# A change to a kernel

A Trainium2 kernel in raw Bass. Each change is traced through the code before it is run; then its result is given, and at the end why.

## The inputs

From the reference program:

~~~python
D_MODEL = 1024
BATCH = 1
SEQ = 512
DEPTH = 2
CHUNK = 64
Q_BLOCK = 128
N_BUCKETS = 32
MAX_DISTANCE = 128
EPS = 1e-6
A_HEADS = D_MODEL // 256
A_QK_DIM = 64
A_V_DIM = 2 * A_QK_DIM
A_WIDTH = A_HEADS * A_V_DIM
CONV_CH = D_MODEL // 2
CONV_WIDTH = 31
EVEN_IN = 3 * A_WIDTH + 2 * CONV_CH
GLA_HEADS = 4
GLA_KEY = D_MODEL // 2
GLA_VAL = D_MODEL
GLA_DK = GLA_KEY // GLA_HEADS
GLA_DV = GLA_VAL // GLA_HEADS
GATE_RANK = 16
GATE_TAU = 16.0
ODD_IN = 2 * GLA_KEY + 2 * GLA_VAL + GATE_RANK
PEER_HEADS = 8
N_KEYS = 128
N_EXPERTS = N_KEYS * N_KEYS
PEER_TOPK = 16
PEER_KEY_DIM = 256
PEER_HALF = PEER_KEY_DIM // 2
TOKEN_BLOCK = 128
kernel_name = "hybrid_diffattn_conformer_gla_peer"
_drawn_inputs = setup_inputs
def setup_inputs(seed: int = 0) -> dict:
    key = jax.random.key(seed)
    ks = iter(jax.random.split(key, 32))
    f32 = jnp.float32
    n_even = (DEPTH + 1) // 2
    n_odd = DEPTH // 2
    def nrm(shape, scale):
        return jax.random.normal(next(ks), shape, f32) * scale
    def gain(shape):
        return 1.0 + nrm(shape, 0.02)
    return {
        "x": nrm((BATCH, SEQ, D_MODEL), 1.0),
        "rel_bias": nrm((N_BUCKETS, A_HEADS), 0.1),
        "ln_mix": gain((DEPTH, D_MODEL)),
        "ln_ffn": gain((DEPTH, D_MODEL)),
        "even_w_in": nrm((n_even, D_MODEL, EVEN_IN), D_MODEL ** -0.5),
        "lam_q1": nrm((n_even, A_QK_DIM), 0.1),
        "lam_k1": nrm((n_even, A_QK_DIM), 0.1),
        "lam_q2": nrm((n_even, A_QK_DIM), 0.1),
        "lam_k2": nrm((n_even, A_QK_DIM), 0.1),
        "subln_g": gain((n_even, A_V_DIM)),
        "conv_w": nrm((n_even, CONV_WIDTH, CONV_CH), CONV_WIDTH ** -0.5),
        "conv_b": nrm((n_even, CONV_CH), 0.02),
        "conv_ln_g": gain((n_even, CONV_CH)),
        "conv_ln_b": nrm((n_even, CONV_CH), 0.02),
        "even_w_out": nrm((n_even, A_WIDTH + CONV_CH, D_MODEL), (A_WIDTH + CONV_CH) ** -0.5),
        "odd_w_in": nrm((n_odd, D_MODEL, ODD_IN), D_MODEL ** -0.5),
        "w_gate2": nrm((n_odd, GATE_RANK, GLA_KEY), GATE_RANK ** -0.5),
        "b_gate2": nrm((n_odd, GLA_KEY), 0.1),
        "gla_norm_g": gain((n_odd, GLA_DV)),
        "odd_w_out": nrm((n_odd, GLA_VAL, D_MODEL), GLA_VAL ** -0.5),
        "peer_w_query": nrm((DEPTH, D_MODEL, PEER_HEADS * PEER_KEY_DIM), D_MODEL ** -0.5),
        "peer_sub_keys": nrm((DEPTH, PEER_HEADS, 2, N_KEYS, PEER_HALF), PEER_HALF ** -0.5),
        "peer_u": nrm((DEPTH, N_EXPERTS, D_MODEL), D_MODEL ** -0.5),
        "peer_v": nrm((DEPTH, N_EXPERTS, D_MODEL), 0.25),
        "ln_final": gain((D_MODEL,)),
    }
def setup_inputs(seed=0):
    import zlib
    import numpy as np
    out = dict(_drawn_inputs(seed))
    spreads = {}
    factors = {'lam_q1': 63.302,
     'conv_ln_g': 2.825,
     'conv_ln_b': 3.035,
     'gla_norm_g': 14.551,
     'ln_final': 8.117,
     'ln_ffn': 3.034,
     'subln_g': 2.951}
    for name, (base, spread) in spreads.items():
        noise = np.random.default_rng([zlib.crc32(name.encode()), seed]).standard_normal(out[name].shape)
        drawn = base * np.exp(spread * noise) if base else spread * noise
        out[name] = __import__('jax').numpy.asarray(drawn.astype(out[name].dtype))
    for name, factor in factors.items():
        out[name] = (out[name] * factor).astype(out[name].dtype)
    return out
~~~

## The kernel

This version passes the check below. Parts that the changes do not touch are left out, as marked.

~~~python
import math
from contextlib import ExitStack
import numpy as np
import concourse.bass as bass
from concourse import mybir
F32 = mybir.dt.float32
BF16 = mybir.dt.bfloat16
U32 = mybir.dt.uint32
F32R = mybir.dt.float32r
ALU = mybir.AluOpType
ACT = mybir.ActivationFunctionType
AX = mybir.AxisListType.X
P = 128
D = 1024
T = 512
KD = D // P
TT = T // P
EPS = 1e-6
HEADS = 4
DV = 128
QK = 64
CT = 4
TAPS = 31
# ... lines 24 to 35 left out
REL = 640
# ... lines 37 to 53 left out
C_GAIN = 0
C_SUBG = C_GAIN + 4 * KD
C_CONVW = C_SUBG + 1
C_CONVB = C_CONVW + CT * TAPS
# ... lines 58 to 61 left out
NCOL = C_LAM + 4
K_ID = 0
K_ONE = K_ID + P
# ... lines 65 to 68 left out
A_RAW = 0
# ... lines 70 to 77 left out
ARENA = A_RING + NBUF * D
def build(nc, x_d, cols_d, const_d, hot_d, relb_d, wmix_d, wz_d, wg2_d, wq_d, u_d, ur0_d, ur1_d, v0_d, v1_d,
# ... lines 80 to 86 left out
    with ExitStack() as ctx:
        def sb(name, shape, dt=F32):
            return ctx.enter_context(nc.sbuf_tensor(name, shape, dt))
        def sem(name):
            return ctx.enter_context(nc.semaphore(name))
        a0 = -(-nc.sbuf_base // 32) * 32
        arena = sb("arena", [P, ARENA])
        xnT = sb("xnT", [P, KD, T])
        xnh = sb("xnh", [P, KD, TD], BF16)
        xnl = sb("xnl", [P, KD, TD], BF16)
        def rounded(name, at, *shape):
            return nc.alloc_sbuf_tensor_at(name, [P, *shape], F32R, offset=a0 + 4 * at)
        x = sb("x_res", [P, TT, D])
        cols = sb("cols", [P, NCOL])
        const = sb("const", [P, NCONST])
        iota_2 = sb("iota_2", [P, P, 2], BF16)
# ... lines 103 to 109 stand in the diff
        std = sb("std", [P, TT])
        rstd = sb("rstd", [P, TT])
        lamp = sb("lamp", [QK, 2])
        lame = sb("lame", [P, 2])
        nlam = sb("nlam", [P, 1])
        subg = sb("subg", [P, 1])
        nmax = sb("nmax", [P, 16, 2])
        esum = sb("esum", [P, 16, 2])
        einv = sb("einv", [P, 16, 2])
        ratio = sb("ratio", [P, 16])
        hss = sb("hss", [P, 16])
        hstd = sb("hstd", [P, 16])
        hrstd = sb("hrstd", [P, 16])
        dcy = sb("dcy", [P, HEADS, NCH])
        ps = ctx.enter_context(nc.psum_tensor("ps", [P, 8, 512], F32))
        def view(at, *shape):
            n = int(np.prod(shape))
            v = arena[:, at:at + n]
            if len(shape) == 1:
                return v
            names = "abcde"[:len(shape)]
            return v.rearrange(f"p ({' '.join(names)}) -> p {' '.join(names)}", **dict(zip(names[1:], shape[1:])))
# ... lines 132 to 138 left out
        ones = const[:, K_ONE:K_ONE + P]
        raw = [view(A_RAW + 4096 * s, TPG, D) for s in range(2)]
        rawf = [view(A_RAW + 4096 * s, TPG * D) for s in range(2)]
        wblk = [view(A_RAW + 4096 * s, KD, 512) for s in range(2)]
# ... lines 143 to 152 left out
        m_qT = view(8192, HEADS, T)
        m_kT = view(10240, HEADS, T)
        m_v = view(12288, TT, 512)
        m_up = view(22528, CT, TAPS - 1 + T)
        m_y = view(24704, CT, T)
        m_cat = view(26752, KD, T)
        m_xs = view(26752, TT, D)
        m_bias = view(30848, HEADS, T)
        m_ao = view(32896, TT, 512)
        m_sig = view(32896, CT, T)
        m_sq = view(22528, CT, T)
        m_e = [view(at, 2, 512) for at in (34944, 35968, 38144)]
        m_pT = view(36992, 2, 512)
        m_tab = view(34944, REL)
        m_std = m_cat[:, 0]
# ... lines 168 to 173 stand in the diff
        g_g = view(16384, TT, D)
        g_z = view(20480, T)
        g_w2 = view(20992, T)
        g_junk = view(20480, DVG)
        g_tot = view(21504, T)
# ... lines 179 to 184 left out
        w_lo = [rounded(f"w_lo{s}", A_RAW + 4096 * s, KD, 512) for s in range(2)]
        w_hi = [rounded(f"w_hi{s}", 30208 + 4096 * s, KD, 512) for s in range(2)]
        x_hi = rounded("x_hi", ARENA, KD, T)
        x_lo = [rounded("x_lo0", ARENA + KD * T, 6, T), rounded("x_lo1", 38400, 2, T)]
        o_lo = rounded("o_lo", 12288, KD, T)
# ... lines 190 to 195 stand in the diff
        wq = qk_w[:, 0:KD * 2 * P].rearrange("p (k c) -> p k c", k=KD)
        sk = qk_w[:, KD * 2 * P:].rearrange("p (s n) -> p s n", s=2)
        o = A_X + 2304
        qT = view(o, 2, T)
# ... lines 200 to 239 left out
        cols_in = sem("cols_in")
# ... lines 241 to 251 left out
        w_in = [sem(f"w_in{s}") for s in range(2)]
        x_new = sem("x_new")
        x_half = sem("x_half")
        prep = sem("prep")
# ... lines 256 to 261 left out
        xt_high = sem("xt_high")
# ... lines 263 to 266 left out
        x_top = sem("x_top")
        q_high = sem("q_high")
# ... lines 269 to 274 stand in the diff
        p_free = sem("p_free")
        o_done = sem("o_done")
# ... lines 277 to 279 left out
        setup_mm = sem("setup_mm")
# ... lines 281 to 283 left out
        conv_done = sem("conv_done")
        st_done = sem("st_done")
        yc_ready = sem("yc_ready")
# ... lines 287 to 344 left out
        out_done = sem("out_done")
        block = ctx.enter_context(nc.Block())
        NB0, NB1 = 7, 9
        Z_BLOCK = NB0
        SPLIT0 = Z_BLOCK + 1
        U0 = 21
        ends = [4, 8, 12, 16, U0, None, None] + [U0 + n for n in (3, 9, 19, 23, 27, 31, 35)]
        used_at = [(p_done, n) for n in ends] + [(o_done, 12), (o_done, 16)]
        used_at[5:7] = [(o_done, 4), (o_done, 8)]
        def turn_bank(k, tt):
            if k == 2:
# ... lines 356 to 361 left out
        after = [1, 0]
        @block.sync
        def _(sp):
# ... lines 365 to 368 left out
            sp.dma_start(cols[:], cols_d).then_inc(cols_in, 16)
            x_load(1)
            sp.dma_start(relb[:], relb_d).then_inc(relb_in, 16)
            x_load(2)
            x_load(3)
            sp.dma_start(m_hot[0:32], hot_d).then_inc(hot_in, 16)
            def first_load():
                pairs = [w.rearrange("p k (a c) -> p (k a) c", c=2 * P) for w in (wblk[0], wmix_d[0])]
                sp.dma_start(pairs[0][:, :, 0:P], pairs[1][:, :, 0:P]).then_inc(w_first, 16)
                sp.dma_start(pairs[0][:, :, P:], pairs[1][:, :, P:]).then_inc(w_in[0], 16)
                sp.dma_start(const[:, K_IOTA:], const_d[:, K_IOTA:]).then_inc(rest_in, 16)
            def block_load(b):
# ... lines 381 to 383 left out
                sp.dma_start(wblk[b % 2], wmix_d[n]).then_inc(w_in[b % 2], 16)
            def peer_loads(L):
# ... lines 386 to 389 left out
                if L == 0:
                    sp.wait_ge(p_done, U0)
# ... lines 392 to 433 left out
            sp.dma_start(skew_d.rearrange("h (j i) r -> (h j) i r", i=HEADS), m_tab.unsqueeze(1).to_broadcast([P, HEADS, REL])).then_inc(tab_out, 16)
# ... lines 435 to 457 left out
            for dh in range(2):
                sp.wait_ge(xs_ready, 5 * TT + dh)
                at = slice(dh * 512, (dh + 1) * 512)
                sp.dma_start(out_d[(TT - 1) * P:, at], f_y[:, TT - 1, at]).then_inc(y_out, 16)
            sp.wait_ge(y_out, 16 * (TT + 1))
# ... lines 463 to 468 stand in the diff
                    pool.wait_ge(gat_free, n - NBUF + 1)
                if g < P and g % TOPK == 0:
# ... lines 471 to 479 left out
            pool.tensor_tensor(g_wz, g_wz, cols[:, C_GAIN + 2 * KD:C_GAIN + 3 * KD].unsqueeze(2).to_broadcast([P, KD, ZR]),
# ... lines 481 to 484 left out
        def _(act):
# ... lines 486 to 490 left out
            def norm_tile(k, tt):
# ... lines 492 to 497 left out
                act.activation(std[:, tt:tt + 1], ss[:, tt:tt + 1], ACT.Sqrt, bias=epsc[:], scale=1.0 / D).then_inc(norm_std, 1)
                if k % 2:
                    act.dma_start(x_keep[tt], x[:, tt]).then_inc(x_kept[tt], 16)
            def norm_low(k, tt):
                act.wait_ge(xt_done, 2 * (TT * k + tt) + 1)
                if k == 2:
                    act.activation(x_hi[:, 0:KD // 2, tt * P:(tt + 1) * P],
                                   ps[:, turn_bank(k, tt)].rearrange("p (k t) -> p k t", t=P), ACT.Copy).then_inc(xt_low, 1)
                    return
                for kd in range(KD // 2):
                    dst = xnT if k == 0 else x_hi
                    dst = xs[:, tt, kd * P:(kd + 1) * P] if k and tt else dst[:, kd, tt * P:(tt + 1) * P]
                    last = act.activation(dst, ps[:, turn_bank(k, tt), kd * P:(kd + 1) * P], ACT.Copy,
                                          scale=cols[:, C_GAIN + KD * k + kd:C_GAIN + KD * k + kd + 1])
                last.then_inc(xt_low, 1)
            unit = [0]
            def unit_out(dst, func=ACT.Copy, scale=1.0, rows=P):
                j = unit[0]
                unit[0] += 1
                act.wait_ge(p_done, j + 1)
                act.activation(dst, ps[0:rows, j % 2], func, scale=scale).then_inc(p_free, 1)
            def mixer0():
# ... lines 520 to 523 left out
                act.wait_ge(cols_in, 16)
# ... lines 525 to 530 left out
                    act.wait_ge(h_out[s], 16)
                    act.wait_ge(g_out[s], 16)
# ... lines 533 to 545 stand in the diff
                    for s in range(2):
                        act.activation(m_e[u % 3][:, s, 0:n], m_e[u % 3][:, s, 0:n], ACT.Exp, scale=-1.0,
                                       bias=nmax[:, u, s:s + 1], accum_out=esum[:, u, s:s + 1]).then_inc(e_ready, 1)
                def evac(u):
# ... lines 550 to 553 left out
                    act.activation(m_pT[:, u % 2, 0:n], ps[:, 6, 0:n], ACT.Copy).then_inc(pt_out, 1)
# ... lines 555 to 560 left out
                def heads_root(at):
                    act.drain()
                    act.activation(hstd[:, at], hss[:, at], ACT.Sqrt, bias=epsc[:], scale=1.0 / DV).then_inc(hstd_ready, 1)
# ... lines 564 to 589 stand in the diff
                    else:
                        exps(u + 1)
# ... lines 592 to 596 left out
                heads_root(slice(12, 16))
                for tt in range(TT):
                    act.wait_ge(tr_done, tt + 1)
                    act.activation(m_cat[:, 0:HEADS, tt * P:(tt + 1) * P], ps[:, 2 + tt].rearrange("p (h t) -> p h t", h=HEADS),
                                   ACT.Copy, scale=subg[:, 0:1]).then_inc(tr_free, 1)
            def weights_hi(b):
                act.wait_ge(w_in[b % 2], 16 * (b // 2 + 1 - b % 2))
                for kd in range(KD):
                    if b < SPLIT0 + 6:
                        gain = cols[:, C_GAIN + 2 * KD + kd:C_GAIN + 2 * KD + kd + 1]
                        act.activation(w_hi[b % 2][:, kd], wblk[b % 2][:, kd], ACT.Copy, scale=gain).then_inc(w_high, 1)
                    elif kd % 2:
                        at = slice(kd - 1, kd + 1)
                        act.activation(w_hi[b % 2][:, at], wblk[b % 2][:, at], ACT.Copy).then_inc(w_high, 2)
            def mixer1():
# ... lines 612 to 622 left out
                act.wait_ge(p_done, j + 1)
                act.wait_ge(pool_prep, 2)
                act.activation(g_z, ps[:, j % 2], ACT.Identity, bias=ident[:, RANK:RANK + 1]).then_inc(p_free, 1)
                unit_out(g_qT[:, 2], scale=float(P) ** -0.5)
                for tt in range(TT):
                    j = unit[0]
                    unit[0] += 1
                    act.wait_ge(p_done, j + 1)
                    act.activation(g_ab[:, tt], ps[:, j % 2], ACT.Copy).then_inc(p_free, 1)
# ... lines 632 to 646 left out
                act.wait_ge(p_done, j + 1)
# ... lines 648 to 650 left out
                last.then_inc(p_free, 1)
# ... lines 652 to 663 left out
                def heads_root(pair):
                    at = slice(2 * HEADS * pair, 2 * HEADS * (pair + 1))
                    act.activation(hstd[:, at], hss[:, at], ACT.Sqrt, bias=epsc[:], scale=1.0 / DVG).then_inc(hstd_ready, 1)
                def heads_out(tt):
                    act.wait_ge(tr_done, TT + tt + 1)
                    src = ps[:, turn_heads(tt) + 1].rearrange("p (a b t) -> p a b t", a=2, b=2)
                    dst = x_hi[:, KD // 2:KD, tt * P:(tt + 1) * P].rearrange("p (a b) t -> p a b t", b=2)
# ... lines 671 to 801 left out
        def _(dve):
# ... lines 803 to 811 left out
            def norm_high(k, tt):
# ... lines 813 to 817 left out
                for kd in range(KD // 2, KD):
                    at = (kd - KD // 2) * P
                    dst = xnT if k == 0 else x_hi
                    dst = xs[:, tt, kd * P:(kd + 1) * P] if k and tt else dst[:, kd, tt * P:(tt + 1) * P]
# ... lines 822 to 833 left out
            def weights_lo(b, first=0, count=KD):
                for kd in range(first, first + count):
                    if b < SPLIT0 + 6:
                        dve.wait_ge(w_high, KD * (b - SPLIT0) + kd + 1)
                        gain = cols[:, C_GAIN + 2 * KD + kd:C_GAIN + 2 * KD + kd + 1]
                        dve.scalar_tensor_tensor(w_lo[b % 2][:, kd], wblk[b % 2][:, kd], gain, w_hi[b % 2][:, kd].bitcast(F32),
                                                 ALU.mult, ALU.subtract).then_inc(w_low, 1)
                    elif kd % 2:
                        at = slice(kd - 1, kd + 1)
                        dve.wait_ge(w_high, KD * (b - SPLIT0) + kd + 1)
                        dve.tensor_tensor(w_lo[b % 2][:, at], wblk[b % 2][:, at], w_hi[b % 2][:, at].bitcast(F32),
                                          ALU.subtract).then_inc(w_low, 2)
            def query_rest(k, tt):
# ... lines 847 to 849 left out
                if tt:
                    src = xs[:, tt].rearrange("p (k t) -> p k t", t=P)
                    dve.tensor_copy(x_hi[:, :, at], src).then_inc(x_top, 1)
# ... lines 853 to 856 left out
                    dve.tensor_tensor(x_rest[:, tt], src, x_hi[:, :, at].bitcast(F32), ALU.subtract).then_inc(xt_rest, 1)
                    return
                dve.wait_ge(x_kept[tt], 16 * (k // 2 + 1))
                for kd in range(KD):
                    first = kd % (KD // 2) * P
# ... lines 862 to 865 left out
            def query_low(L, h):
                for p in range(2):
                    at = slice(4 * p, 4 * p + 4)
                    dve.wait_ge(q_high, 2 * (PH * L + h) + p + 1)
                    dve.tensor_tensor(wq_lo[:, at], wq[:, at], wq_hi[h][:, at].bitcast(F32), ALU.subtract).then_inc(q_low, 1)
            def split_tile(tt):
# ... lines 872 to 874 left out
                dve.tensor_tensor(xnl[:, :, at], src, xnh[:, :, at], ALU.subtract).then_inc(xn_split, 1)
# ... lines 876 to 881 left out
            def project_out(m):
                for step, (tt, dh) in enumerate(out_steps[m]):
# ... lines 884 to 887 left out
                    dve.tensor_tensor(xp, xp, ps[:, j % 2], ALU.add).then_inc(o_free, 1)
# ... lines 889 to 897 left out
            def mixer0():
                norm_tile(0, 0)
                dve.wait_ge(cols_in, 16)
                dve.tensor_tensor(lamp[:, 0:1], cols[0:QK, C_LAM:C_LAM + 1], cols[0:QK, C_LAM + 1:C_LAM + 2], ALU.mult)
                dve.tensor_tensor(lamp[:, 1:2], cols[0:QK, C_LAM + 2:C_LAM + 3], cols[0:QK, C_LAM + 3:C_LAM + 4], ALU.mult)
# ... lines 903 to 909 stand in the diff
                norm_tile(0, 3)
                dve.wait_ge(setup_mm, 2)
                dve.tensor_copy(m_tab, ps[:, 2:4].rearrange("p a b -> p (a b)")[:, 0:REL]).then_inc(tab_ready, 1)
# ... lines 913 to 915 left out
                dve.tensor_copy(iota_2[:], iota.unsqueeze(2).to_broadcast([P, P, 2]))
                dve.wait_ge(pool_prep, 1)
                def gate(ct):
                    dve.wait_ge(p_free, 2 * ct + 2)
                    u = m_up[:, ct, TAPS - 1:]
                    dve.tensor_tensor(u, u, m_sig[:, ct], ALU.mult)
                def tap(ct, j):
                    w = cols[:, C_CONVW + ct * TAPS + j:C_CONVW + ct * TAPS + j + 1]
                    u = m_up[:, ct, j:j + T]
# ... lines 925 to 946 stand in the diff
                    dve.wait_ge(l_done, u + 1)
                    for s in range(2):
                        dve.tensor_tensor_reduce(m_e[u % 3][:, s, 0:n], ps[:, 2 + 2 * (u % 2) + s, 0:n], m_bias[:, h, T - n:T],
                                                 -(QK ** -0.5), 3e38, ALU.add, ALU.min, nmax[:, u, s:s + 1]).then_inc(l_read, 1)
                    dve.drain().then_inc(nm_ready, 1)
                def combine(u):
# ... lines 953 to 959 left out
                    dve.scalar_tensor_tensor(e1, e2, ratio[:, u:u + 1], e1, ALU.mult, ALU.add).then_inc(p_ready, 1)
# ... lines 961 to 964 left out
                def scale_heads(tt):
                    for h in range(HEADS):
                        u = HEADS * tt + h
                        a = m_ao[:, tt, h * DV:(h + 1) * DV]
# ... lines 969 to 990 stand in the diff
                        dve.drain()
# ... lines 992 to 1002 stand in the diff
                dve.wait_ge(hstd_ready, 1)
                dve.reciprocal(hrstd[:, 0:12], hstd[:, 0:12])
# ... lines 1005 to 1014 left out
            def mixer1():
                weights_lo(SPLIT0 + 1)
                for tt in range(TT):
# ... lines 1018 to 1020 left out
                    dve.scalar_tensor_tensor(g_ab[:, tt], g_rl[:, tt], 2.0, g_ab[:, tt], ALU.mult, ALU.add).then_inc(lg_size, 1)
                dve.wait_ge(lg_abs, 1)
                dve.tensor_tensor(g_nla, g_rl, g_ab, ALU.add).then_inc(nla_ready, 1)
                for tt in range(TT):
                    if tt == 2:
                        weights_lo(SPLIT0 + 2)
                    dve.wait_ge(p_free, U0 + (12, 13, 17, 19)[tt])
                    dve.tensor_tensor(g_k[:, tt], g_k[:, tt], g_dec[:, tt], ALU.mult).then_inc(kdec_ready, 1)
                def states(n):
                    hp, i = n // TT, n % TT
                    dve.wait_ge(kv_done, n + 1)
                    for c in (2 * i, 2 * i + 1):
                        for h in (2 * hp, 2 * hp + 1):
# ... lines 1034 to 1036 left out
                            else:
                                dve.wait_ge(st_ready, 4 * n + h % 2 + (1 if c % 2 else -1))
                                dve.scalar_tensor_tensor(g_st[:, c, h], g_st[:, c - 1, h], dcy[:, h, c:c + 1], kv,
                                                         ALU.mult, ALU.add).then_inc(st_ready, 1)
                def gated_heads(tt):
                    dve.wait_ge(go_ss, HEADS * (tt + 1))
                    dve.wait_ge(p_free, U0 + 15 + TT + 2 * TT + TT + tt + 1)
# ... lines 1044 to 1056 left out
                def heads_out(tt):
                    dve.wait_ge(tr_done, TT + tt + 1)
                    src = ps[:, turn_heads(tt)].rearrange("p (a b t) -> p a b t", a=2, b=2)
                    dst = x_hi[:, 0:KD // 2, tt * P:(tt + 1) * P].rearrange("p (a b) t -> p a b t", b=2)
# ... lines 1061 to 1105 left out
            def peer(L):
# ... lines 1107 to 1267 left out
                def scale(k):
# ... lines 1269 to 1371 left out
        def _(pe):
# ... lines 1373 to 1396 left out
            def arrived(b):
                pe.wait_ge(w_in[b % 2], 16 * (b // 2 + 1))
            def unit_bank():
                j = unit[0]
                unit[0] += 1
                if j >= 2:
                    pe.wait_ge(p_free, j - 1)
                return ps[:, j % 2]
            def by_columns(b, c, cols_of=P):
                arrived(b)
                bank = unit_bank()
                at = slice(c * P, c * P + cols_of)
                for kd in range(KD):
                    last = pe.matmul(bank[0:cols_of], wblk[b % 2][:, kd, at], xnT[:, kd], start=kd == 0, stop=kd == KD - 1)
                last.then_inc(p_done, 1)
            def by_tokens(b, tt):
                arrived(b)
                bank = unit_bank()
# ... lines 1415 to 1422 left out
            def split_columns(b, c):
                weights_rounded(b)
                bank = unit_bank()
# ... lines 1426 to 1432 left out
                last.then_inc(p_done, 1)
            def split_tokens(b, tt):
                weights_rounded(b)
                bank = unit_bank()
# ... lines 1437 to 1443 left out
                last.then_inc(p_done, 1)
# ... lines 1445 to 1468 left out
            def project_out(m, b0, src, order, between, begun=0):
                seen = [False, False]
                for step, (tt, dh) in enumerate(out_steps[m]):
# ... lines 1472 to 1480 left out
                    for n, (kd, done, count) in enumerate(order):
                        if tt == 0 and n < begun:
                            continue
                        if dh == 0 and count[tt]:
                            pe.wait_ge(done, count[tt])
# ... lines 1486 to 1494 left out
            def mixer0():
# ... lines 1496 to 1506 left out
                pe.wait_ge(xt_low, 1)
                pe.wait_ge(xt_high, 1)
# ... lines 1509 to 1516 stand in the diff
                                         start=kd == 0, stop=kd == KD - 1)
                    return last
                pe.wait_ge(w_first, 16)
                pe.wait_ge(xt_low, 2)
                pe.wait_ge(xt_high, 2)
                banks = unit_bank(), unit_bank()
                first_half(banks[0], 0, slice(0, T // 2))
                turned(0, 3)
                first_half(banks[1], 2, slice(0, T // 2))
                all_turned(0)
                for bank, c in zip(banks, (0, 2)):
# ... lines 1528 to 1538 stand in the diff
                    i, h = u // HEADS, u % HEADS
                    n = P * (i + 1)
                    if 1 <= u < HEADS:
                        pe.wait_ge(p_free, 13 + u)
                    if u >= 2:
                        pe.wait_ge(l_read, 2 * (u - 1))
                    for s in range(2):
                        at = slice(s * QK, (s + 1) * QK)
                        last = pe.matmul(ps[:, 2 + 2 * (u % 2) + s, 0:n], m_qT[at, h, i * P:(i + 1) * P], m_kT[at, h, 0:n],
# ... lines 1548 to 1555 left out
                        last = pe.transpose(ps[:, 6, k * P:(k + 1) * P], m_e[u % 3][:, 0, k * P:(k + 1) * P], ident)
                    last.then_inc(pt_done, 1)
# ... lines 1558 to 1578 stand in the diff
                        arrived(5 + dh)
                    for ct in range(first, first + 2):
                        if dh == 0:
                            pe.wait_ge(conv_out, ct + 1)
                        pe.matmul(ps[:, dh], m_cat[:, CT + ct, 0:P], wblk[(5 + dh) % 2][:, CT + ct], start=ct == 0, stop=False)
                def heads(tt):
                    for h in range(HEADS):
                        pe.wait_ge(heads_ready, HEADS * tt + h + 1)
                        last = pe.transpose(ps[:, 2 + tt, h * P:(h + 1) * P], m_ao[:, tt, h * DV:(h + 1) * DV], ident)
# ... lines 1588 to 1625 stand in the diff
                    if u:
                        values(u - 1)
# ... lines 1628 to 1633 left out
                project_out(0, 5, m_cat, [(CT + ct, conv_out, (ct + 1, 0, 0, 0)) for ct in range(CT)]
                            + [(h, tr_free, (1, 2, 4, 4)) for h in range(HEADS)], other_heads, begun=CT)
            def mixer1():
# ... lines 1637 to 1650 left out
                pe.wait_ge(xt_high, TT * 2 + 2)
# ... lines 1652 to 1658 left out
                for h in range(2):
                    q_half(q_banks[h], h, halves[1]).then_inc(p_done, 1)
                pe.wait_ge(z_gain, 1)
                bank = unit_bank()
# ... lines 1663 to 1667 left out
                last.then_inc(p_done, 1)
                z_unit = unit[0]
                split_columns(b, 2)
                pe.wait_ge(p_free, z_unit)
                pe.wait_ge(wg2_in, 16)
                for tt in range(TT):
                    bank = unit_bank()
                    pe.matmul(bank, g_z[:, tt * P:(tt + 1) * P], g_w2, start=True, stop=True).then_inc(p_done, 1)
# ... lines 1676 to 1679 left out
                for tt in range(TT):
                    bank = unit_bank()
                    pe.matmul(bank, const[:, K_SFX:K_SFX + P], g_nla[:, tt], start=True, stop=True).then_inc(p_done, 1)
                bank = unit_bank()
                for tt in range(TT):
                    last = pe.matmul(bank[32 * tt:32 * tt + 32], const[:, K_IND:K_IND + 32], g_nla[:, tt], start=True, stop=True)
                last.then_inc(p_done, 1)
# ... lines 1687 to 1720 left out
                bank = unit_bank()
# ... lines 1722 to 1751 left out
            def peer(L):
# ... lines 1753 to 1762 left out
                def rest_tokens(h, s, tiles, parts, stop):
                    at, cols_at = part(h, s, tiles)
                    bank = ps[:, 2 + s, at].rearrange("p (a t) -> p a t", t=P)
# ... lines 1766 to 1842 left out
                def batch(first, b):
# ... lines 1844 to 1847 left out
                    for t in range(BT):
                        g = ps[:, 2 + 2 * (b % 2) + t // 4, (t % 4) * P:(t % 4 + 1) * P]
                        first, high, low = [k[:, t // 2, :, t % 2] for k in hot]
# ... lines 1851 to 1915 left out
def kernel(**inputs):
# ... lines 1917 to 1928 left out
    cols = np.concatenate([
# ... lines 1930 to 1944 left out
    w_in, w_odd = arr("even_w_in")[0], arr("odd_w_in")[0]
# ... lines 1946 to 1974 left out
~~~

## The check

Each version is built for the chip and then run in the instruction-level simulator with its race detector on. The run must end, and the outputs must be finite and agree with the reference within bounds. A version can fail by a data race, a semaphore race, a deadlock, NaN or inf, wrong values, a read of memory that it has not written, or a refusal by the build. The simulator fills memory that was never written with NaN and refuses most reads of bytes that still belong to an earlier tile.

## Change 1, to the kernel above

~~~diff
--- before.py
+++ after.py
@@ -103,7 +103,6 @@
         zeros = sb("zeros", [P, T], BF16)
         epsc = sb("epsc", [P, 1])
         relb = sb("relb", [32, HEADS])
-        relb8 = sb("relb8", [32, HEADS, 32])
         prime = sb("prime", [4, P])
         waiter = sb("waiter", [P, 2])
         ss = sb("ss", [P, TT])
@@ -168,6 +167,7 @@
         m_rs = m_cat[:, 1]
         m_junk = view(38016, P)
         m_hot = view(30848, REL)
+        relb8 = view(39680, HEADS, 32)[0:32]
         g_qT = view(8192, HEADS, T)
         g_k = view(10240, TT, 512)
         g_v = view(12288, TT, D)
@@ -190,6 +190,12 @@
         x_rest = rounded("x_rest", ARENA + KD * T + KD * TD, TT, KD, P)
         wq_lo = rounded("wq_lo", A_X, KD, 2 * P)
         wq_hi = [rounded("wq_hi0", A_X + 2304, KD, 2 * P)] + [rounded("wq_hi1", A_GR, KD, 2 * P)] * (PH - 1)
+        t_lo = x_hi
+        t_hi6 = rounded("t_hi6", 39168, T)
+        t_hi7 = ctx.enter_context(nc.sbuf_tensor("t_hi7", [P, T], F32R))
+        m_whi = [rounded(f"m_whi{s}", 14336 + 4096 * s, KD, 512) for s in range(2)]
+        def t_hi(kd):
+            return x_lo[0][:, kd] if kd < 6 else (t_hi6, t_hi7)[kd - 6][:]
         def x_low(kd):
             return x_lo[kd // 6][:, kd % 6]
         qk_w = view(A_X, KD * 2 * P + 2 * NK)
@@ -269,6 +275,11 @@
         q_low = sem("q_low")
         x_kept = [sem(f"x_kept{tt}") for tt in range(TT)]
         x_back = sem("x_back")
+        t_high = sem("t_high")
+        t_rest = sem("t_rest")
+        m_high = sem("m_high")
+        m_low = sem("m_low")
+        far_conv = sem("far_conv")
         w_high = sem("w_high")
         w_low = sem("w_low")
         p_done = sem("p_done")
@@ -463,6 +474,33 @@
         @block.gpsimd
         def _(pool):
             pool.memset(m_up[:, :, 0:TAPS - 1], 0.0).then_inc(pool_prep, 1)
+            def weights_lo0(b):
+                for kd in range(0, KD, 2):
+                    at = slice(kd, kd + 2)
+                    pool.wait_ge(m_high, KD * (b - 1) + kd + 2)
+                    pool.tensor_tensor(w_lo[b % 2][:, at], wblk[b % 2][:, at], m_whi[b % 2][:, at].bitcast(F32),
+                                       ALU.subtract).then_inc(m_low, 2)
+            def far_taps(first, count):
+                ct = CT - 1
+                for j in range(first, first + count):
+                    w = cols[:, C_CONVW + ct * TAPS + j:C_CONVW + ct * TAPS + j + 1]
+                    u = m_up[:, ct, j:j + T]
+                    pool.drain()
+                    if j == 0:
+                        pool.tensor_scalar(m_y[:, ct], u, w, cols[:, C_CONVB + ct:C_CONVB + ct + 1], ALU.mult, ALU.add)
+                    else:
+                        pool.scalar_tensor_tensor(m_y[:, ct], u, w, m_y[:, ct], ALU.mult, ALU.add)
+            weights_lo0(1)
+            weights_lo0(2)
+            pool.wait_ge(cols_in, 16)
+            pool.wait_ge(p_free, 2 * CT)
+            pool.tensor_tensor(m_up[:, CT - 1, TAPS - 1:], m_up[:, CT - 1, TAPS - 1:], m_sig[:, CT - 1], ALU.mult)
+            far_taps(0, 6)
+            weights_lo0(3)
+            far_taps(6, 7)
+            weights_lo0(4)
+            far_taps(13, TAPS - 13)
+            pool.drain().then_inc(far_conv, 1)
             def gather(L, g):
                 n = 2 * P * L + g
                 if n >= NBUF:
@@ -533,13 +571,29 @@
                 act.wait_ge(setup_mm, 1)
                 act.wait_ge(tab_ready, 1)
                 act.activation(lame[:], ps[:, 3, 256:258], ACT.Exp).then_inc(setup_ev, 1)
-                for n in range(2):
-                    for c in range(2):
-                        unit_out(m_up[:, 2 * n + c, TAPS - 1:])
-                        unit_out(m_sig[:, 2 * n + c], ACT.Sigmoid)
-                for dst in (m_qT, m_kT):
+                act.wait_ge(xt_high, TT)
+                act.drain()
+                for kd in range(0, 6, 2):
+                    act.activation(x_lo[0][:, kd:kd + 2], xnT[:, kd:kd + 2], ACT.Copy).then_inc(t_high, 2)
+                for kd in range(6, KD):
+                    act.activation(t_hi(kd), xnT[:, kd], ACT.Copy).then_inc(t_high, 1)
+                def weights_hi0(b):
+                    act.wait_ge(w_in[b % 2], 16 * (b // 2 + 1))
+                    if b >= 3:
+                        act.wait_ge(p_done, 4 * (b - 1))
+                    for kd in range(0, KD, 2):
+                        at = slice(kd, kd + 2)
+                        act.activation(m_whi[b % 2][:, at], wblk[b % 2][:, at], ACT.Copy).then_inc(m_high, 2)
+                for ct in range(CT):
+                    unit_out(m_up[:, ct, TAPS - 1:])
+                    unit_out(m_sig[:, ct], ACT.Sigmoid)
+                    if ct % 2 == 0:
+                        weights_hi0(1 + ct // 2)
+                for n, dst in enumerate((m_qT, m_kT)):
                     for c in range(4):
                         unit_out(dst[:, c])
+                        if c == 1:
+                            weights_hi0(3 + n)
                 def exps(u):
                     act.wait_ge(nm_ready, u + 1)
                     n = P * (u // HEADS + 1)
@@ -564,26 +618,27 @@
                 exps(0)
                 for u in range(16):
                     if u == 1:
+                        unit_out(m_v[:, 0])
+                    if u == 4:
+                        unit_out(m_v[:, 1])
+                    if u == 6:
                         for ct in range(CT):
                             act.wait_ge(yc_ready, ct + 1)
                             act.activation(m_sq[:, ct], m_y[:, ct], ACT.Square).then_inc(sq_ready, 1)
-                        unit_out(m_v[:, 0])
-                    if u == 3:
+                    if u == 7:
+                        unit_out(m_v[:, 2])
+                    if u == 8:
                         j = unit[0]
                         unit[0] += 1
                         act.wait_ge(p_done, j + 1)
                         act.activation(m_std, ps[:, j % 2], ACT.Sqrt, bias=epsc[:], scale=1.0 / (CT * P)).then_inc(cstd_ready, 1)
                         act.drain().then_inc(p_free, 1)
-                    if u == 4:
-                        unit_out(m_v[:, 1])
-                    if u == 6:
+                    if u == 11:
                         for ct in range(CT):
                             act.wait_ge(cn_ready, ct + 1)
                             act.activation(m_cat[:, CT + ct], m_y[:, ct], ACT.Silu, bias=cols[:, C_LNB + ct:C_LNB + ct + 1],
                                            scale=cols[:, C_LNG + ct:C_LNG + ct + 1]).then_inc(conv_out, 1)
-                    if u == 7:
-                        unit_out(m_v[:, 2])
-                    if u == 11:
+                    if u == 12:
                         unit_out(m_v[:, 3])
                     if u == 15:
                         heads_root(slice(0, 12))
@@ -903,7 +958,7 @@
                 dve.tensor_scalar(subg[:], cols[:, C_SUBG:C_SUBG + 1], 1.0 - LAM_INIT, None, ALU.mult)
                 norm_tile(0, 1)
                 dve.wait_ge(relb_in, 16)
-                dve.tensor_scalar(relb8[:], relb[:].unsqueeze(2).to_broadcast([32, HEADS, 32]), QK ** 0.5, None, ALU.mult).then_inc(prep, 1)
+                dve.tensor_scalar(relb8, relb[:].unsqueeze(2).to_broadcast([32, HEADS, 32]), QK ** 0.5, None, ALU.mult).then_inc(prep, 1)
                 norm_high(0, 0)
                 norm_tile(0, 2)
                 norm_high(0, 1)
@@ -925,22 +980,33 @@
                     if j == 0:
                         return dve.tensor_scalar(m_y[:, ct], u, w, cols[:, C_CONVB + ct:C_CONVB + ct + 1], ALU.mult, ALU.add)
                     return dve.scalar_tensor_tensor(m_y[:, ct], u, w, m_y[:, ct], ALU.mult, ALU.add)
+                def token_rest():
+                    dve.wait_ge(p_done, 4)
+                    dve.wait_ge(t_high, KD)
+                    for kd in range(0, 6, 2):
+                        dve.tensor_tensor(t_lo[:, kd:kd + 2], xnT[:, kd:kd + 2], x_lo[0][:, kd:kd + 2].bitcast(F32),
+                                          ALU.subtract).then_inc(t_rest, 2)
+                    for kd in range(6, KD):
+                        dve.tensor_tensor(t_lo[:, kd], xnT[:, kd], t_hi(kd).bitcast(F32), ALU.subtract).then_inc(t_rest, 1)
                 tapped = [0] * CT
-                for channels, count in (((0,), 16), ((0, 1), 15), ((1, 2), 8), ((1, 3), 8), ((2, 3), 23)):
+                def taps(channels, count):
                     for ct in channels:
                         if tapped[ct] == 0:
                             gate(ct)
                     for _ in range(count):
                         dve.drain()
                         for ct in channels:
-                            last = tap(ct, tapped[ct])
+                            tap(ct, tapped[ct])
                             tapped[ct] += 1
+                for channels, count in (((0,), 16), ((0, 1), 15), ((1, 2), 10), ((2,), 15)):
+                    taps(channels, count)
+                    if channels == (0,):
+                        token_rest()
                     if channels == (0, 1):
                         dve.wait_ge(bias_in, 16)
                         dve.memset(m_bias[0:CHUNK, :, T - CHUNK:T], NEG)
                         dve.wait_ge(setup_ev, 1)
                         dve.scalar_tensor_tensor(nlam[:], lame[:, 1:2], -LAM_INIT, lame[:, 0:1], ALU.add, ALU.subtract)
-                assert tapped == [TAPS] * CT
                 def logits(u):
                     i, h = u // HEADS, u % HEADS
                     n = P * (i + 1)
@@ -969,22 +1035,30 @@
                         dve.tensor_scalar(a, a, hrstd[:, u:u + 1], None, ALU.mult).then_inc(heads_ready, 1)
                 logits(0)
                 logits(1)
-                dve.tensor_tensor(m_sig[:, 0], m_y[:, 0], m_y[:, 1], ALU.add)
-                dve.tensor_tensor(m_sig[:, 1], m_y[:, 2], m_y[:, 3], ALU.add)
-                dve.drain()
-                dve.tensor_tensor(m_sig[:, 0], m_sig[:, 0], m_sig[:, 1], ALU.add).then_inc(conv_done, 1)
                 for u in range(16):
                     combine(u)
-                    if u == 0:
+                    if u == 5:
                         dve.wait_ge(st_done, 1)
                         for ct in range(CT):
-                            dve.scalar_tensor_tensor(m_y[:, ct], ps[:, 7], -1.0 / (CT * P), m_y[:, ct],
+                            dve.scalar_tensor_tensor(m_y[:, ct, 0:T - P], ps[:, 7, P:T], -1.0 / (CT * P), m_y[:, ct, 0:T - P],
+                                                     ALU.mult, ALU.add)
+                            dve.scalar_tensor_tensor(m_y[:, ct, T - P:T], ps[:, 6, T - P:T], -1.0 / (CT * P), m_y[:, ct, T - P:T],
                                                      ALU.mult, ALU.add).then_inc(yc_ready, 1)
                     if u + 2 < 16:
                         if u >= 1:
                             dve.wait_ge(pt_done, u)
                         logits(u + 2)
-                    if u == 1:
+                    if u < 3:
+                        taps((1, 2), 2)
+                    if u == 4:
+                        assert tapped == [TAPS] * (CT - 1) + [0]
+                        dve.wait_ge(far_conv, 1)
+                        dve.drain()
+                        dve.tensor_tensor(m_sig[:, 2], m_y[:, 0], m_y[:, 1], ALU.add)
+                        dve.tensor_tensor(m_sig[:, 3], m_y[:, 2], m_y[:, 3], ALU.add)
+                        dve.drain()
+                        dve.tensor_tensor(m_sig[:, 2], m_sig[:, 2], m_sig[:, 3], ALU.add).then_inc(conv_done, 1)
+                    if u == 6:
                         for pair in range(2):
                             dve.wait_ge(sq_ready, 2 * pair + 2)
                             dve.tensor_tensor(m_sig[:, 2 + pair], m_sq[:, 2 * pair], m_sq[:, 2 * pair + 1], ALU.add)
@@ -992,11 +1066,11 @@
                         dve.tensor_tensor(m_sig[:, 2], m_sig[:, 2], m_sig[:, 3], ALU.add).then_inc(sq_sum, 1)
                     if u >= 2:
                         values_out(u - 2)
-                    if u == 3:
+                    if u == 9:
                         dve.wait_ge(cstd_ready, 1)
                         dve.reciprocal(m_rs, m_std)
                         dve.drain()
-                    if u == 5:
+                    if u == 10:
                         for ct in range(CT):
                             dve.tensor_tensor(m_y[:, ct], m_y[:, ct], m_rs, ALU.mult).then_inc(cn_ready, 1)
                 values_out(14)
@@ -1509,8 +1583,8 @@
                 pe.wait_ge(prep, 1)
                 pe.matmul(ps[:, 3, 256:258], ones[0:QK], lamp[:], start=True, stop=True).then_inc(setup_mm, 1)
                 pe.wait_ge(hot_in, 16)
-                pe.matmul(ps[:, 2], relb8[:].rearrange("p h j -> p (h j)"), m_hot[0:32, 0:512], start=True, stop=True)
-                pe.matmul(ps[:, 3, 0:REL - 512], relb8[:].rearrange("p h j -> p (h j)"), m_hot[0:32, 512:REL], start=True, stop=True).then_inc(setup_mm, 1)
+                pe.matmul(ps[:, 2], relb8.rearrange("p h j -> p (h j)"), m_hot[0:32, 0:512], start=True, stop=True)
+                pe.matmul(ps[:, 3, 0:REL - 512], relb8.rearrange("p h j -> p (h j)"), m_hot[0:32, 512:REL], start=True, stop=True).then_inc(setup_mm, 1)
                 def first_half(bank, c, at):
                     for kd in range(KD):
                         last = pe.matmul(bank[:, at], wblk[0][:, kd, c * P:(c + 1) * P], xnT[:, kd, at],
@@ -1528,11 +1602,34 @@
                     first_half(bank, c, slice(T // 2, T)).then_inc(p_done, 1)
                 for c in (1, 3):
                     by_columns(0, c)
-                for c in (0, 2, 1, 3):
-                    by_columns(1, c)
-                for b in range(2, 4):
-                    for c in range(4):
-                        by_columns(b, c)
+                def high_high(bank, b, c):
+                    pe.wait_ge(m_high, KD * b)
+                    pe.wait_ge(t_high, KD)
+                    for kd in range(KD):
+                        pe.matmul(bank, m_whi[b % 2][:, kd, c * P:(c + 1) * P], t_hi(kd), start=kd == 0, stop=False)
+                def high_rest(bank, b, c, stop):
+                    pe.wait_ge(t_rest, KD)
+                    for kd in range(KD):
+                        last = pe.matmul(bank, m_whi[b % 2][:, kd, c * P:(c + 1) * P], t_lo[:, kd], start=False,
+                                         stop=stop and kd == KD - 1)
+                    return last
+                def low_high(bank, b, c, stop):
+                    pe.wait_ge(m_low, KD * b)
+                    for kd in range(KD):
+                        last = pe.matmul(bank, w_lo[b % 2][:, kd, c * P:(c + 1) * P], t_hi(kd), start=False,
+                                         stop=stop and kd == KD - 1)
+                    return last
+                banks = unit_bank(), unit_bank()
+                for bank, c in zip(banks, (0, 2)):
+                    high_high(bank, 1, c)
+                    low_high(bank, 1, c, False)
+                for bank, c in zip(banks, (0, 2)):
+                    high_rest(bank, 1, c, True).then_inc(p_done, 1)
+                for b, c in [(1, 1), (1, 3)] + [(b, c) for b in (2, 3) for c in range(4)]:
+                    bank = unit_bank()
+                    high_high(bank, b, c)
+                    high_rest(bank, b, c, False)
+                    low_high(bank, b, c, True).then_inc(p_done, 1)
                 pe.wait_ge(p_free, 13)
                 pe.wait_ge(setup_ev, 1)
                 def logits(u):
@@ -1558,21 +1655,24 @@
                 def values(u):
                     i, h = u // HEADS, u % HEADS
                     pe.wait_ge(pt_out, u + 1)
-                    if u == 0:
-                        pe.wait_ge(yc_ready, CT)
-                    else:
+                    if u:
                         pe.wait_ge(ao_out, u)
                     if h == 0:
-                        pe.wait_ge(p_free, (17, 19, 20, 21)[i])
+                        pe.wait_ge(p_free, (17, 18, 19, 21)[i])
                     for k in range(i + 1):
                         last = pe.matmul(ps[:, 7, 0:DV], m_pT[:, u % 2, k * P:(k + 1) * P],
                                          m_v[:, k, h * DV:(h + 1) * DV], start=k == 0, stop=k == i)
                     last.then_inc(ao_done, 1)
                 def v_part(bank, tt, first, count):
                     at = slice(tt * P, (tt + 1) * P)
-                    for kd in range(first, first + count):
-                        last = pe.matmul(bank, xnT[:, kd, at], wblk[0][:, kd], start=kd == 0, stop=kd == KD - 1)
-                    if first + count == KD:
+                    steps = [(x, m_whi[0], kd) for kd in range(KD) for x in (t_hi(kd), t_lo[:, kd])]
+                    steps += [(t_hi(kd), w_lo[0], kd) for kd in range(KD)]
+                    if tt == 0 and first + count == len(steps):
+                        pe.wait_ge(m_low, 4 * KD)
+                    for n in range(first, first + count):
+                        tokens, weights, kd = steps[n]
+                        last = pe.matmul(bank, tokens[:, at], weights[:, kd], start=n == 0, stop=n == len(steps) - 1)
+                    if first + count == len(steps):
                         last.then_inc(p_done, 1)
                 def conv_part(dh, first):
                     if first == 0:
@@ -1588,38 +1688,39 @@
                     last.then_inc(tr_done, 1)
                 logits(0)
                 logits(1)
-                arrived(4)
+                pe.wait_ge(m_high, 4 * KD)
                 v_bank = unit_bank()
-                v_part(v_bank, 0, 0, 4)
-                pe.wait_ge(conv_done, 1)
-                pe.matmul(ps[:, 7], ones, m_sig[:, 0], start=True, stop=True).then_inc(st_done, 1)
+                v_part(v_bank, 0, 0, 12)
                 logits(2)
                 for u in range(16):
                     turn(u)
                     if u + 3 < 16:
                         logits(u + 3)
                     if u == 0:
-                        v_part(v_bank, 0, 4, 4)
+                        v_part(v_bank, 0, 12, 4)
+                        v_part(v_bank, 0, 16, 8)
                     if u == 2:
+                        v_bank = unit_bank()
+                        v_part(v_bank, 1, 0, 12)
+                    if u == 3:
+                        v_part(v_bank, 1, 12, 12)
+                    if 4 <= u < 7:
+                        if u == 4:
+                            v_bank = unit_bank()
+                        v_part(v_bank, 2, 8 * (u - 4), 8)
+                    if u == 5:
+                        pe.wait_ge(conv_done, 1)
+                        pe.matmul(ps[:, 7, P:T], ones, m_sig[:, 2, 0:T - P], start=True, stop=True)
+                        pe.matmul(ps[:, 6, T - P:T], ones, m_sig[:, 2, T - P:T], start=True, stop=True).then_inc(st_done, 1)
+                    if u == 7:
                         bank = unit_bank()
                         pe.wait_ge(sq_sum, 1)
                         pe.matmul(bank, ones, m_sig[:, 2], start=True, stop=True).then_inc(p_done, 1)
-                        v_bank = unit_bank()
-                        v_part(v_bank, 1, 0, 4)
-                    if u == 3:
-                        v_part(v_bank, 1, 4, 4)
-                    if u == 4:
-                        v_bank = unit_bank()
-                        v_part(v_bank, 2, 0, 2)
-                    if u == 5:
-                        v_part(v_bank, 2, 2, 4)
-                    if u == 6:
-                        v_part(v_bank, 2, 6, 2)
-                    if u == 7:
-                        v_bank = unit_bank()
-                    if 7 <= u < 11:
-                        v_part(v_bank, 3, 2 * (u - 7), 2)
-                    if u == 11:
+                    if 8 <= u < 12:
+                        if u == 8:
+                            v_bank = unit_bank()
+                        v_part(v_bank, 3, 6 * (u - 8), 6)
+                    if u == 12:
                         pe.wait_ge(p_free, U0)
                     if 12 <= u < 16:
                         conv_part((u - 12) // 2, 2 * ((u - 12) % 2))
~~~

### Trace

1. Hunks in order.
- `relb8` moves from its own tensor to arena words 39680..39807. `t_lo` aliases `x_hi` (the bytes of `xnT`). `t_hi` is `x_lo[0]`, `t_hi6` (39168..39679) and a new `t_hi7`. `m_whi` takes 14336..22527.
- Five semaphores are added: `t_high`, `t_rest`, `m_high`, `m_low`, `far_conv`.
- Pool forms weight remainders for blocks 1 to 4 and runs all 31 taps of channel 3.
- ACT rounds tokens and weights, and its `unit_out` calls move.
- DVE adds `token_rest`, spreads taps into u < 3, and moves the layer-norm steps. The statistics are read from bank 7 columns 128..511 and bank 6 columns 384..511.
- PE splits blocks 1 to 4 into three products, re-cuts `v_part`, moves the statistics matmul to u=5, and drops `yc_ready` before `values(0)`.

2. Arena layout. `m_v` ends at 14336, `m_whi` ends at 22528 where `m_up` begins, `m_e[2]` ends at 39168, `t_hi6` ends at 39680, `relb8` ends at 39808. No mixer-0 view printed overlaps these. `ARENA`'s constants are left out, so its upper bound cannot be checked. Growth is 2048 − 512 = 1536 bytes per partition, and no total can be formed.

3. Is the in-place token split safe? ACT waits `xt_high` TT and drains, then copies `xnT` into the high parts. DVE waits `p_done` 4, so block 0's reads of `xnT` are over, and `t_high` KD, then writes `t_lo` over `xnT`. PE takes `t_rest` KD before `high_rest`. Counts: 3·2+2 = 8 on both. Closed by those waits.

4. Is the in-place weight split safe? `w_lo[s]` lies on `wblk[s]`. Pool for b=1, kd=0 waits `m_high` 2, and for b=4, kd=6 waits 32. ACT gives 2 per pair after reading that pair. PE waits `m_low` 8b. Reuse of `m_whi`: b=3 waits `p_done` 8, b=4 waits `p_done` 12, the ends of blocks 1 and 2. Reloads of `wblk` follow `ends` 4, 8, 12, 16, U0, which still close after `low_high`. Every block-1..3 unit finishes all three products before its `p_done`.

5. Can the start deadlock? ACT emits units 0,1, then rounds block 1, then units 2,3. PE needs `p_free` 3 and 4 for units 4,5, which those supply. `t_rest` follows DVE's 16 taps, needing only `p_free` 2. Pool needs `p_free` 8 before tap 0 and forms block 3's remainders later. PE block 3 needs `m_low` 24, and Pool's six taps before it need nothing later from PE. Block 4 needs `p_done` 12. No cycle.

6. Units. v0 is j=16, v1 17, v2 18, the square sum 19, v3 20. ACT's order at u=1, 4, 7, 8, 12 is the same. `values` waits 17, 18, 19, 21 match the positions of v0, v1, v2, v3. PE at u=8 needs `p_free` 19, given by ACT at u=7. `v_part` counts are 12+4+8, 12+12, 8·3, 6·4, each 24. `m_low` 32 is taken on the first tile's last eight steps.

7. Taps. Channel 0: 16+15 = 31. Channel 1: 15+10+6 = 31. Channel 2: 10+15+6 = 31. Channel 3 on Pool: 6+7+18 = 31. Each DVE or Pool round begins with a drain, and `far_conv` rides on a Pool drain. DVE waits for it before summing. Pool's operands are all SBUF. The Trainium skill does not say whether Pool takes `scalar_tensor_tensor`.

8. `m_sig` and `m_ao` share bytes. `values_out(0)` writes tile 0 at u=2, after channel 0's gate. The statistics now use `m_sig[2]` and `[3]`, and tile 2 is first written by `values_out(8)` at u=10. `values(8)` follows the square-sum matmul of u=7 on PE. `m_sq` lands on `m_up` only after `yc_ready`, hence after all taps.

9. Bank 7. The statistics matmul runs at PE u=5, then `values(4)` waits `ao_out` 4. `values_out(3)` is issued on DVE at u=5 after the statistics read, so `values(4)` cannot write bank 7 beside it. `values_out(3)` itself reads columns 0..127 after `st_done`, and the `start` flag clears bits, not data. Ordered.

10. Bank 6. Does anything order the statistics matmul against `evac(5)`? PE at u=5: `turn(5)` writes bank 6 and raises `pt_done` to 6; ACT may then run `act.activation(m_pT[:, u % 2, 0:n], ps[:, 6, 0:n], ACT.Copy).then_inc(pt_out, 1)` with n=256. PE goes on to `logits(8)` (`l_read` 14, from DVE's `logits(6)` at u=4), eight `v_part` steps with no wait, then `conv_done`. That was raised at DVE u=4, while `turn(5)` consumes `combine(5)`, so it is already met. PE writes `ps[:, 6, T - P:T]`. The latest `pt_out` tie is 5, from evac(4); 6 is waited on only by `values(5)` in the next trip, or by unseen lines of `turn(6)`. So ACT's read and PE's write of bank 6 have no edge.

11. Do disjoint columns save it? ACT has columns 0..255, PE 384..511. The Trainium skill's PSUM page says that two engines on one bank and quadrant collide even at different addresses, reads against reads included. DVE's read `ps[:, 6, T - P:T]` waits only `st_done`; it too is unordered with `evac(5)`. DVE against `turn(6)` is ordered through `combine(6)`. By contrast, the older code has ACT wait `tab_ready` before reading bank 3, which DVE also reads.

12. How likely is actual overlap? The `v_part` steps give ACT about a microsecond, so `evac(5)` often ends first; a check by time could miss it, while a check by ordering reports it.

13. Later chain: `yc_ready` at DVE u=5, squares at ACT u=6, square sum at DVE u=6, PE u=7, root at ACT u=8, reciprocal at DVE u=9, scaling at u=10, Silu at ACT u=11, `conv_part` at PE u=12. Each precedes its waiter, with no cycle.

14. Weighing: synchronisation of the splits, units and bytes closes. The open fault is bank 6 at u=5, shared by PE or DVE with ACT's `evac(5)` without a semaphore. The forecast is a PSUM bank conflict, with real doubt because the columns are disjoint and the timing is usually apart.

Verdict before the run: it fails with a data race (chance of passing: 45 in 100).

### Result

The version was refused by the build.

~~~text
ValueError: I-501: Engine Pool is invalid for TensorScalarPtr instruction. Must be DVE. A scalar_tensor_tensor runs only on the Vector engine (DVE), and the compiler refuses the program. Use nc.vector.scalar_tensor_tensor
  line 2073, in kernel: build(nc, *aps)
  line 474, in build: @block.gpsimd
  line 498, in _: far_taps(0, 6)
  line 492, in far_taps: pool.scalar_tensor_tensor(m_y[:, ct], u, w, m_y[:, ct], ALU.mult, ALU.add)
~~~

## Trying a fix

The build refuses `pool.scalar_tensor_tensor` in `far_taps`, a form only DVE runs. Line 498 is `far_taps(0, 6)`; line 492 is its `else` branch. The first round, j = 0, got through with `pool.tensor_scalar`; j = 1 is refused, as the other 29 taps would be. The change set it off by moving channel 3's taps from DVE to Pool and keeping DVE's fused form; no other printed Pool line uses it. The repair has to supply a multiply and an add that Pool accepts, a wait or an explicit drain between them, and T words of scratch. `m_sig[:, CT - 1]` serves: Pool's gate is its last reader, the drain before tap 0 follows that gate, and DVE rewrites it only after `far_conv`. Moving the taps back to DVE would undo the change.

~~~diff
--- before.py
+++ after.py
@@ -490,5 +490,7 @@
                         pool.tensor_scalar(m_y[:, ct], u, w, cols[:, C_CONVB + ct:C_CONVB + ct + 1], ALU.mult, ALU.add)
                     else:
-                        pool.scalar_tensor_tensor(m_y[:, ct], u, w, m_y[:, ct], ALU.mult, ALU.add)
+                        pool.tensor_scalar(m_sig[:, ct], u, w, None, ALU.mult)
+                        pool.drain()
+                        pool.tensor_tensor(m_y[:, ct], m_y[:, ct], m_sig[:, ct], ALU.add)
             weights_lo0(1)
             weights_lo0(2)
~~~

Both replacements are forms already built on Pool in this version. The round's opening drain covers reuse of the scratch, the new one covers the product, and `far_conv` still follows the last add. No memory or count is added, and `m_ao` tile 3 is first written long after. The main risk is a fault the refusal hid: bank 6, where the statistics matmul and `evac(5)` have no printed edge but touch disjoint columns. That leaves a pass likelier than not. Chance of passing: 66 in 100.

The patched version failed with a data race.

~~~text
PsumBankConflict: PSUM bank conflict (core 0): Activation READ(ps) and the earlier PE WRITE(ps) both use PSUM bank 6, partitions 0-31, and nothing orders them: the earlier instruction is PE instruction #485 and engine Activation is only synchronized with PE instructions through #473. Two engines may not access one 2048-byte PSUM bank within the same 32-partition quadrant at the same time, reads included and whether or not their bytes overlap (here partitions 0-127 on PE and 0-127 on Activation): the bank is one single-ported RAM per partition and the hardware does not arbitrate. On trn2 the NEFF runs to completion and NRT reports TRAINIUM_NC_ERROR_TYPE_PSUM_COLLISION (NRT_EXEC_COMPLETED_WITH_ERR, code 1004), a colliding read can return corrupted data and a colliding Activation or DVE write is mostly dropped; measured for every pairing of a PE write, an Activation read or write and a DVE read or write in one block, clean across quadrants and across banks. Order the two with a semaphore wait, or put them on different banks. (neuron-cc's scheduler fences such pairs, in a pass concourse 
~~~

### A second try, on top of the first

The first fault is gone: Pool's taps build and run, and the bank 6 fault of steps 10 and 11, which the refusal hid, now shows. In PE's trip u = 5, `turn(5)` ends with the `pt_done` increment that releases `evac(5)`. Then come two matmuls of `logits(8)`, eight of `v_part` and two statistics matmuls, the second into bank 6. That is twelve instructions, the distance from #473, ACT's last tie, to #485, PE's write. PE's last `pt_out` wait there is 5, for `evac(4)`; the change set this off by moving the statistics' last 128 columns to bank 6. PE needs `pt_out` 6 before that matmul. This also orders DVE's bank 6 read after `evac(5)`, through `st_done`. The message is cut after its advice.

~~~diff
--- before.py
+++ after.py
@@ -1714,4 +1714,5 @@
                         pe.wait_ge(conv_done, 1)
                         pe.matmul(ps[:, 7, P:T], ones, m_sig[:, 2, 0:T - P], start=True, stop=True)
+                        pe.wait_ge(pt_out, 6)
                         pe.matmul(ps[:, 6, T - P:T], ones, m_sig[:, 2, T - P:T], start=True, stop=True).then_inc(st_done, 1)
                     if u == 7:
~~~

The wait puts `evac(5)` before both the PE write and the DVE read of bank 6; `turn(6)` likely follows that read through `combine(6)`. The new risk is a deadlock: `evac(5)` likely runs in ACT's trip 5, after `exps(6)`, whose logits DVE forms at u = 4. ACT first waits for `yc_ready` in trip 6, so no cycle appears, but the call of `evac` is left out. A further hidden fault remains possible. Chance of passing: 80 in 100.

The patched version passed the check.

The run confirms that Pool's taps and the ordered bank 6 pass, though not on a chip. Both patches cure. They give up the overlap with `evac(5)` and the fused tap. "forms already built on Pool": `pool.tensor_scalar` with `None` was new. "last `pt_out` wait there is 5" rests on left-out lines of `turn`: the last printed wait before that matmul is 4, in `values(3)`. The place of `evac` and the wait of `turn(6)` on `combine(6)` also rest on left-out lines. The disjoint columns that the first try counted in favour of a pass were no ground for one, as the second message shows.

## Why change 1 failed

An operation's legality depends on the engine that issues it as well as on the memory of its operands: by the builder's message `scalar_tensor_tensor` runs only on the Vector engine. Before the change `tap` issued it as `dve.scalar_tensor_tensor`. The second fault's rule is on the Trainium skill's PSUM page: bank and quadrant decide a collision, not columns. Before the change the statistics stayed out of bank 6.

The trace in hindsight. Step 7 met the place and left open whether Pool takes `scalar_tensor_tensor`. It checked the memory ("Pool's operands are all SBUF") and the tap counts, but not whether the engine may issue the operation. Step 14 then dropped the question, so an unanswered legality question counted as no risk. The verdict was right that the version fails, but the data race that it named was not what stopped it. In the printed code every earlier `scalar_tensor_tensor` is a `dve.` call, and the printed Pool compute calls were only `memset` and `tensor_tensor`. The new Pool call was the first of its kind there, and a refusal at build comes ahead of any race.

The race was real and came second. Steps 10 and 11 found it, and the run after the first patch reported it. Step 14's doubt over disjoint columns was misplaced, since step 11 already held the rule. In step 10 the printed tie at that point is `pt_out` 4, from `values(3)`; 5 is waited on by `values(4)` at the end of the trip, or by unseen lines of `turn(5)`. Either falls short of 6. The patched version supplies that wait and passes.

To carry over. When a change moves a computation from one engine to another, check each operation for engine legality as well as operand memory, above all `scalar_tensor_tensor`, which this build accepts only on DVE. An open legality question ranks ahead of any suspected race, because the build comes first; the race may still be there behind it.
